# A change to a kernel

A Trainium2 kernel in Tile for eight cores. Each change is traced through the code before it is run; then its result is given, and at the end why.

## The inputs

From the reference program:

~~~python
D_MODEL = 2048
BATCH = 1
SEQ = 256
DEPTH = 1
CHUNK = 64
Q_BLOCK = 128
MLA_HEADS = 8
MLA_Q_LORA = 512
MLA_KV_LORA = 256
MLA_NOPE = 128
MLA_ROPE = 64
MLA_V = 128
ROPE_THETA = 10000.0
FOX_HEADS = 8
FOX_HEAD_DIM = 128
D_FF = 4 * D_MODEL
EPS = 1e-6
OFF_CQ = 0
OFF_CKV = OFF_CQ + MLA_Q_LORA
OFF_KR = OFF_CKV + MLA_KV_LORA
OFF_FQ = OFF_KR + MLA_ROPE
OFF_FK = OFF_FQ + FOX_HEADS * FOX_HEAD_DIM
OFF_FV = OFF_FK + FOX_HEADS * FOX_HEAD_DIM
OFF_FF = OFF_FV + FOX_HEADS * FOX_HEAD_DIM
OFF_G = OFF_FF + FOX_HEADS
D_IN = OFF_G + 2 * D_MODEL
kernel_name = "hybrid_mla_fox_gated_block"
_drawn_inputs = setup_float32
def setup_float32(seed: int = 0) -> dict:
    key = jax.random.key(0)
    ks = jax.random.split(key, 20)
    f32 = jnp.float32
    def w(k, shape, fan_in):
        return jax.random.normal(k, shape, f32) * (fan_in ** -0.5)
    def gain(k, shape):
        return 1.0 + 0.02 * jax.random.normal(k, shape, f32)
    return {
        "x": jax.random.normal(ks[0], (BATCH, SEQ, D_MODEL), f32),
        "attn_norm": gain(ks[1], (DEPTH, D_MODEL)),
        "w_in": w(ks[2], (DEPTH, D_MODEL, D_IN), D_MODEL),
        "fox_f_bias": jax.random.uniform(ks[3], (DEPTH, FOX_HEADS), f32, 1.0, 6.0),
        "q_norm": gain(ks[4], (DEPTH, MLA_Q_LORA)),
        "w_uq": w(ks[5], (DEPTH, MLA_Q_LORA, MLA_HEADS * (MLA_NOPE + MLA_ROPE)), MLA_Q_LORA),
        "kv_norm": gain(ks[6], (DEPTH, MLA_KV_LORA)),
        "w_ukv": w(ks[7], (DEPTH, MLA_KV_LORA, MLA_HEADS * (MLA_NOPE + MLA_V)), MLA_KV_LORA),
        "w_mla_branch": w(ks[8], (DEPTH, MLA_HEADS * MLA_V, D_MODEL), MLA_HEADS * MLA_V),
        "w_fox_branch": w(ks[9], (DEPTH, FOX_HEADS * FOX_HEAD_DIM, D_MODEL), FOX_HEADS * FOX_HEAD_DIM),
        "w_out": w(ks[10], (DEPTH, D_MODEL, D_MODEL), D_MODEL),
        "mlp_norm": gain(ks[11], (DEPTH, D_MODEL)),
        "w_up": w(ks[12], (DEPTH, D_MODEL, D_FF), D_MODEL),
        "w_down": w(ks[13], (DEPTH, D_FF, D_MODEL), D_FF),
        "final_norm": gain(ks[14], (D_MODEL,)),
    }
def setup_float32(seed=0):
    import zlib
    import numpy as np
    out = dict(_drawn_inputs(seed))
    spreads = {}
    factors = {'attn_norm': 8.0, 'q_norm': 8.0, 'kv_norm': 8.0, 'mlp_norm': 9.471, 'final_norm': 7.739}
    for name, (base, spread) in spreads.items():
        noise = np.random.default_rng([zlib.crc32(name.encode()), seed]).standard_normal(out[name].shape)
        drawn = base * np.exp(spread * noise) if base else spread * noise
        out[name] = __import__('jax').numpy.asarray(drawn.astype(out[name].dtype))
    for name, factor in factors.items():
        out[name] = (out[name] * factor).astype(out[name].dtype)
    return out
def setup_inputs():
    return {k: jnp.asarray(v).astype(jnp.bfloat16) for k, v in setup_float32(0).items()}
~~~

## The kernel

This version passes the check below. Lines that stand in the diff are not repeated here, as marked.

~~~python
import math
import numpy as np
import concourse.bass as bass
from concourse import mybir
BF = mybir.dt.bfloat16
HF = mybir.dt.float16
F32 = mybir.dt.float32
AF = mybir.ActivationFunctionType
OP = mybir.AluOpType
AX = mybir.AxisListType
P = 128
D = 2048
EPS = 1e-6
NEG = -1.0e30
CORES = ("core_a", "core_b", "hbm")
GROUPS = [list(range(8))]
LOGSET = "natural_log_exp_and_others"
def input_shard_spec():
    c = CORES
    return {
        "fox_f_bias": (None, c),
        "w_uq": (None, None, c),
        "w_ukv": (None, None, c),
# ... lines 24 to 29 stand in the diff
def rope_table():
    pos = np.arange(256, dtype=np.float32)
    inv = 1.0 / (10000.0 ** (np.arange(0, 64, 2, dtype=np.float32) / 64))
    ang = inv[:, None] * pos[None, :]
    cos, sin = np.cos(ang), np.sin(ang)
    t = np.zeros((64, 2, 256), np.float32)
    t[:32, 0], t[32:, 0] = cos, cos
    t[:32, 1], t[32:, 1] = -sin, sin
    return t
def kernel(tc, ins, outs):
    nc = tc.nc
    sync_dep = mybir.DependencyInfo(mybir.DependencyClass.Sync, mybir.DependencyReason.DATA)
    chain = []
    def wload(out, in_, depth=2):
        d = nc.sync.dma_start(out=out, in_=in_)
        chain.append(d)
        if len(chain) > depth:
            tc.add_manual_dep(d.ins, chain[-1 - depth].ins.name, sync_dep, reason="load window")
    rope = nc.inline_tensor(rope_table(), name="rope_table")
    out_v = outs[0].rearrange("b (t p) d -> p (b t) d", p=P)
    x_v = ins["x"].rearrange("b (t p) d -> p (b t) d", p=P)
    win = ins["w_in"].rearrange("l (k p) n -> p (l k) n", p=P)
    def kview(name):
        return ins[name].rearrange("l (k p) n -> p (l k) n", p=P)
    with (
        tc.sbuf_pool(name="sb", bufs=1) as sb,
        tc.psum_pool(name="pa", bufs=4) as pa,
        tc.psum_pool(name="pt", bufs=2) as pt,
        tc.psum_pool(name="pq", bufs=2) as pq,
    ):
        def S(name, shape, dt=BF, tag=None):
            return sb.tile(shape, dt, name=name, tag=tag or name)
        def acc():
            return pa.tile([P, 512], F32, name="acc")
        def small():
            return pq.tile([P, 512], F32, name="small")
        ident = S("ident", [P, P])
        nc.gpsimd.memset(ident[:], 0.0)
        nc.gpsimd.affine_select(out=ident[:], in_=ident[:], compare_op=OP.not_equal, fill=1.0,
                                base=0, pattern=[[-1, P]], channel_multiplier=1)
        identh = S("identh", [P, P], HF)
        nc.gpsimd.tensor_copy(identh[:], ident[:])
        nc.scalar.preload_act_table_set(LOGSET)
        pid = nc.sync.partition_id()
# ... lines 74 to 81 stand in the diff
        def wslice(name, off, tag):
            w = S(name, [P, 16, P], tag=tag)
            for i in range(2):
                wload(w[:, 8 * i : 8 * i + 8, :], win[:, 8 * i : 8 * i + 8, bass.ds(pid * 128 + off, 128)])
            return w
        wc = wslice("wc", 0, "L0")
        wuq = S("wuq", [P, 4, 192])
        wload(wuq[:], kview("w_uq"))
        wukv = S("wukv", [P, 2, 256])
        nc.sync.dma_start(out=wukv[:], in_=kview("w_ukv"))
        cs = S("cs", [64, 2, 256], F32)
        nc.sync.dma_start(out=cs[:], in_=rope[:])
        wk = wslice("wk", 1856, "L1")
        wq = wslice("wq", 832, "L2")
        wff = S("wff", [P, 16, 1])
        nc.sync.dma_start(out=wff[:], in_=win[:, :, bass.ds(pid + 3904, 1)])
        wv = wslice("wv", 2880, "L3")
        wg = [[S(f"wg{b}{i}", [P, 8, 256], tag=f"L{4 + 2 * b + i}") for i in range(2)] for b in range(2)]
        for b in (0, 1):
            for i in range(2):
                wload(wg[b][i][:], win[:, 8 * i : 8 * i + 8, bass.ds(pid * 256 + 3912 + 2048 * b, 256)])
        xc = S("xc", [P, 2, 256])
        nc.sync.dma_start(out=xc[:], in_=x_v[:, :, bass.ds(pid * 256, 256)])
        wbr = {}
        for nm in ("w_mla_branch", "w_fox_branch"):
            wbr[nm] = S(nm, [P, 8, 256])
            wload(wbr[nm][:], kview(nm))
        wo = [S(f"wo{i}", [P, 8, 256]) for i in range(2)]
        for i in range(2):
            wload(wo[i][:], kview("w_out")[:, 8 * i : 8 * i + 8, :])
# ... lines 112 to 118 stand in the diff
            for i in range(2):
                wload(wdn[j][i][:], kview("w_down")[:, 4 * i : 4 * i + 4, 512 * j : 512 * j + 512])
        ones = S("ones", [P, P])
        nc.gpsimd.memset(ones[:], 1.0)
        U = S("U", [P, 256])
        nc.gpsimd.memset(U[:], 1.0)
        nc.gpsimd.affine_select(out=U[:], in_=U[:], compare_op=OP.is_ge, fill=0.0,
                                base=0, pattern=[[1, 256]], channel_multiplier=-1)
        mfox = S("mfox", [P, P])
        nc.gpsimd.memset(mfox[:], 0.0)
        nc.gpsimd.affine_select(out=mfox[:], in_=mfox[:], compare_op=OP.is_ge, fill=NEG,
                                base=0, pattern=[[-1, P]], channel_multiplier=1)
        mmla = S("mmla", [P, P])
        nc.gpsimd.memset(mmla[:], 0.0)
        nc.gpsimd.memset(mmla[0:64, 64:128], NEG)
        roll = S("roll", [64, 64], HF)
        nc.gpsimd.tensor_copy(roll[:, 0:32], ident[0:64, 32:64])
# ... lines 136 to 144 stand in the diff
            nc.scalar.activation(tmp, in_, AF.Ln, scale=1.0 / n, bias=epst[0 : in_.shape[0], 0:1])
            nc.scalar.activation(out, tmp, AF.Exp, scale=-0.5)
        cqa = S("cqa", [P, 8, 256], HF)
        oma = S("oma", [P, 8, 256])
        ofa = S("ofa", [P, 8, 256])
        ma = [S(f"ma{t}", [P, 8, 256]) for t in range(2)]
        ha = [S(f"ha{t}", [P, 8, 256]) for t in range(2)]
# ... lines 152 to 172 stand in the diff
                                               in1=xt[t][:, 1024:2048], op0=OP.mult, op1=OP.mult, accum_out=ss2[:, 1:2])
                r = S(f"rx{t}", [P, 1], F32)
# ... lines 175 to 185 stand in the diff
                    else:
# ... lines 187 to 247 stand in the diff
                    nc.tensor.matmul(pc[:, t : t + 1], sqk[:, k, t * P : t * P + P], ones[:, 0:1], start=k == 0, stop=k == 1)
            for t in range(2):
                for k in range(4):
                    nc.tensor.matmul(pc[:, 2 + t : 3 + t], sqq[:, k, t * P : t * P + P], ones[:, 0:1], start=k == 0, stop=k == 3)
            rc = S("rc", [P, 4], F32)
            rct = S("rct", [P, 4], F32)
# ... lines 254 to 326 stand in the diff
            sp = S("sp", [P, 2], F32)
            nc.vector.tensor_scalar(sp[:], z[:], -1.0, 0.0, op0=OP.mult, op1=OP.max)
            nc.vector.tensor_tensor(sp[:], sp[:], ze[:], op=OP.add)
            sphb = S("sphb", [P, 2])
            nc.vector.tensor_copy(sphb[:], sp[:])
            sphi = S("sphi", [P, 2], F32)
            nc.vector.tensor_copy(sphi[:], sphb[:])
            splo = S("splo", [P, 2], F32)
            nc.vector.tensor_tensor(splo[:], sp[:], sphi[:], op=OP.subtract)
            lf = S("lf", [P, 2, 2, P])
# ... lines 337 to 348 stand in the diff
                nc.tensor.matmul(ps[:, 0:nk], fqT[:, t * P : t * P + P], fkT[:, 0:nk], start=True, stop=False)
                for tt in range(t + 1):
# ... lines 351 to 357 stand in the diff
                ps = acc()
                for j in range(2):
                    for k in range(16):
# ... lines 361 to 402 stand in the diff
                for k in range(16):
                    for j in range(8):
# ... lines 405 to 430 stand in the diff
                    for k in range(8):
                        nc.tensor.matmul(ps[:], uT[t][:, k, :], wdn[jj][k // 4][:, k % 4, :], start=k == 0, stop=k == 7)
                    src = ps[:].rearrange("p (s f) -> p s f", s=8)
                    if t:
                        nc.vector.tensor_scalar(part[:, :, t, :], src, r2[:, t : t + 1], None, op0=OP.mult)
                    else:
# ... lines 437 to 460 stand in the diff
~~~

## The check

Each version is built for the chip and then run in the instruction-level simulator with its race detector on. The run must end, and the outputs must be finite and agree with the reference within bounds. A version can fail by a data race, a semaphore race, a deadlock, NaN or inf, wrong values, a read of memory that it has not written, or a refusal by the build. The simulator fills memory that was never written with NaN and refuses most reads of bytes that still belong to an earlier tile. Tile gives a tile its slot at its first write; tiles of one tag take their slots in the order in which the code first writes them, while other ready work may be reordered; a deadlock over slots is found when the kernel is built.

## Change 1, to the kernel above

~~~diff
--- before.py
+++ after.py
@@ -24,6 +24,7 @@
         "w_mla_branch": (None, None, c),
         "w_fox_branch": (None, None, c),
         "w_out": (None, None, c),
+        "mlp_norm": (None, c),
         "w_up": (None, None, c),
         "w_down": (None, c, None),
     }
@@ -74,8 +75,8 @@
         xt = [S(f"xt{t}", [P, D]) for t in range(2)]
         for t in range(2):
             wload(xt[t][:], x_v[:, t, :])
-        gst = S("gst", [38, P])
-        for nm, r0, n in (("attn_norm", 0, 16), ("q_norm", 16, 4), ("kv_norm", 20, 2), ("mlp_norm", 22, 16)):
+        gst = S("gst", [24, P])
+        for nm, r0, n in (("attn_norm", 0, 16), ("q_norm", 16, 4), ("kv_norm", 20, 2), ("mlp_norm", 22, 2)):
             nc.scalar.dma_start(out=gst[r0 : r0 + n, :], in_=ins[nm].rearrange("l (k p) -> (l k) p", p=P))
         fb = S("fb", [P, 1])
         nc.scalar.dma_start(out=fb[:], in_=ins["fox_f_bias"].broadcast_to((P, 1)))
@@ -112,7 +113,7 @@
         wup = [S(f"wup{i}", [P, 2, 1024]) for i in range(8)]
         for i in range(8):
             wload(wup[i][:], kview("w_up")[:, 2 * i : 2 * i + 2, :])
-        gfr = S("gfr", [1, D])
+        gfr = S("gfr", [1, D], tag="cs")
         nc.sync.dma_start(out=gfr[:], in_=ins["final_norm"].rearrange("(o d) -> o d", o=1))
         wdn = [[S(f"wdn{j}{i}", [P, 4, 512], tag=f"L{2 * j + i}") for i in range(2)] for j in range(4)]
         for j in range(4):
@@ -136,9 +137,6 @@
         nc.gpsimd.tensor_copy(roll[:, 32:64], ident[0:64, 0:32])
         ident2 = S("ident2", [P, P])
         nc.gpsimd.tensor_tensor(ident2[:], ident[:], ident[:], op=OP.add)
-        pidp = nc.gpsimd.partition_id()
-        selm = S("selm", [P, 64])
-        nc.gpsimd.tensor_copy(selm[:], ident[:, bass.ds((pidp % 2) * 64, 64)])
         epst = S("epst", [P, 1], F32)
         nc.gpsimd.memset(epst[:], EPS)
         def rsqrt_mean(out, in_, n, tmp):
@@ -152,21 +150,22 @@
         ssa = [S(f"ssa{t}", [P, 8, 1], F32) for t in range(2)]
         da = [S(f"da{j}", [P, 8, P]) for j in range(4)]
         h3a = [S(f"h3a{j}", [P, 8, P]) for j in range(4)]
-        shared = [cqa, oma, ofa, ma[0], ma[1], ha[0], ha[1], ssa[0], ssa[1]] + da + h3a
-        with tc.collective(replica_groups=GROUPS, shared_outs=[s[:] for s in shared], sems=len(shared)) as cc:
+        hra = S("hra", [P, 8, 512])
+        shared = [cqa, oma, ofa, ma[0], ma[1], ha[0], ha[1], ssa[0], ssa[1]] + da + h3a + [hra]
+        E = mybir.EngineType
+        with tc.manual_schedule(engines={E.PE, E.DVE, E.Activation, E.Pool, E.SP}), tc.collective(replica_groups=GROUPS, shared_outs=[s[:] for s in shared], sems=len(shared)) as cc:
             slot = {id(s): cc.sems[i] for i, s in enumerate(shared)}
             def gather(dst, src):
                 inc = cc.remote_dma_broadcast_einops(dst[:], src[:], remote_sem=slot[id(dst)], repeat="R p f -> S p R f")
                 cc.wait_inc(slot[id(dst)], inc, acquire=[dst[:]])
-            gps = pt.tile([P, 38], BF, name="tp")
-            nc.tensor.transpose(gps[:], gst[:], ident[0:38, 0:38])
-            g = S("g", [P, 38], F32)
-            nc.vector.tensor_copy(g[:], gps[:])
+            gps = pt.tile([P, 24], BF, name="tp")
+            nc.tensor.transpose(gps[:], gst[:], ident[0:24, 0:24])
+            g = S("g", [P, 24], F32)
             xT = S("xT", [P, 16, 256], HF, tag="W1")
             junk = S("junk", [P, 1024])
             junk2 = S("junk2", [P, 1024])
-            rx = []
-            for t in range(2):
+            xn = [S(f"xn{t}", [P, D], HF, tag=f"X{t}") for t in range(2)]
+            def x_norm(t):
                 ss2 = S(f"ss2{t}", [P, 2], F32)
                 nc.scalar.activation(junk[:], xt[t][:, 0:1024], AF.Square, accum_out=ss2[:, 0:1])
                 nc.vector.scalar_tensor_tensor(out=junk2[:], in0=xt[t][:, 1024:2048], scalar=1.0,
@@ -175,11 +174,10 @@
                 rt = S(f"rxt{t}", [P, 1], F32)
                 nc.vector.tensor_tensor(r[:], ss2[:, 0:1], ss2[:, 1:2], op=OP.add)
                 rsqrt_mean(r[:], r[:], D, rt[:])
-                rx.append(r)
-            for t in range(2):
-                xn = S(f"xn{t}", [P, D], HF, tag=f"X{t}")
                 for hh in range(2):
-                    nc.vector.tensor_scalar(xn[:, 1024 * hh : 1024 * hh + 1024], xt[t][:, 1024 * hh : 1024 * hh + 1024], rx[t][:, 0:1], None, op0=OP.mult)
+                    sl = slice(1024 * hh, 1024 * hh + 1024)
+                    nc.vector.tensor_scalar(xn[t][:, sl], xt[t][:, sl], r[:, 0:1], None, op0=OP.mult)
+            def x_transpose(t):
                 for k0, n, eng in ((0, 8, 0), (8, 2, 0), (10, 6, 1)):
                     if eng:
                         tp = pt.tile([P, 8, P], HF, name="tp")
@@ -187,61 +185,101 @@
                         tp = pq.tile([P, 8, P], HF, name="small")
                     for k in range(n):
                         kk = k0 + k
-                        nc.tensor.transpose(tp[:, k, :], xn[:, kk * P : kk * P + P], identh[:])
+                        nc.tensor.transpose(tp[:, k, :], xn[t][:, kk * P : kk * P + P], identh[:])
                     dst = xT[:, k0 : k0 + n, t * P : t * P + P]
                     if eng:
                         for k in range(n):
                             nc.scalar.mul(dst[:, k, :], tp[:, k, :], g[:, k0 + k : k0 + k + 1])
                     else:
                         nc.vector.tensor_tensor(dst, tp[:, 0:n, :], g[:, k0 : k0 + n].unsqueeze(2).broadcast_to((P, n, P)), op=OP.mult)
-            ps = acc()
-            for k in range(16):
-                nc.tensor.matmul(ps[:, 0:256], wc[:, k, :], xT[:, k, :], start=k == 0, stop=k == 15)
+            x_norm(0)
+            nc.vector.tensor_copy(g[:], gps[:])
+            x_norm(1)
+            x_transpose(0)
+            x_transpose(1)
+            def proj_T(w):
+                ps = acc()
+                for k in range(16):
+                    nc.tensor.matmul(ps[:, 0:256], w[:, k, :], xT[:, k, :], start=k == 0, stop=k == 15)
+                return ps
+            def warm(n):
+                ps = small()
+                for _ in range(n):
+                    nc.tensor.matmul(ps[:], ident[:], junk2[:, 0:512], start=True, stop=True)
+            ps = proj_T(wc)
             cqm = S("cqm", [P, 256], HF)
             nc.vector.tensor_copy(cqm[:], ps[:, 0:256])
             gather(cqa, cqm)
             wuqs = S("wuqs", [P, 4, 256], HF)
             for k in range(4):
                 nc.vector.tensor_scalar(wuqs[:, k, 0:192], wuq[:, k, :], g[:, 16 + k : 17 + k], 1.0 / math.sqrt(192.0), op0=OP.mult, op1=OP.mult)
-                nc.vector.tensor_copy(wuqs[:, k, 192:224], wuqs[:, k, 160:192])
-                nc.vector.tensor_copy(wuqs[:, k, 224:256], wuqs[:, k, 128:160])
+            nc.vector.tensor_copy(wuqs[:, :, 192:224], wuqs[:, :, 160:192])
+            nc.vector.tensor_copy(wuqs[:, :, 224:256], wuqs[:, :, 128:160])
             wukvs = S("wukvs", [P, 2, 256], HF)
             for k in range(2):
                 nc.vector.tensor_scalar(wukvs[:, k, :], wukv[:, k, :], g[:, 20 + k : 21 + k], None, op0=OP.mult)
-            def attend(name, t, ps, sc, v, oT):
-                nk = P * (t + 1)
-                nmx = S(f"nmx{name}{t}", [P, 1], F32)
-                nc.vector.reduce_max(out=nmx[:], in_=ps[:, 0:nk], axis=AX.X, negate=True)
-                rs = S(f"rs{name}{t}", [P, 1], F32)
-                p = S(f"p{name}{t}", [P, 256])
-                if sc is not None:
-                    nc.vector.tensor_tensor(nmx[:], nmx[:], sc, op=OP.mult)
-                    nc.scalar.activation(p[:, 0:nk], ps[:, 0:nk], AF.Exp, bias=nmx[:, 0:1], scale=sc, accum_out=rs[:])
-                else:
-                    nc.scalar.activation(p[:, 0:nk], ps[:, 0:nk], AF.Exp, bias=nmx[:, 0:1], accum_out=rs[:])
-                ri = S(f"ri{name}{t}", [P, 1], F32)
-                nc.vector.reciprocal(ri[:], rs[:])
-                dg = S(f"dg{name}{t}", [P, P])
-                nc.vector.tensor_scalar(dg[:], ident[:], ri[:, 0:1], None, op0=OP.mult)
-                pps = small()
-                for kb in range(t + 1):
-                    nc.tensor.matmul(pps[:, kb * P : kb * P + P], p[:, kb * P : kb * P + P], dg[:], start=True, stop=True)
-                pT = S(f"pT{name}{t}", [P, 256])
-                nc.vector.tensor_copy(pT[:, 0:nk], pps[:, 0:nk])
-                ops = small()
-                for kb in range(t + 1):
-                    nc.tensor.matmul(ops[:, 0:P], v[:, kb, :], pT[:, kb * P : kb * P + P], start=kb == 0, stop=kb == t)
-                nc.scalar.copy(oT[:, t * P : t * P + P], ops[:, 0:P])
+            fbf = S("fbf", [P, 1], F32)
+            nc.vector.tensor_copy(fbf[:], fb[:])
+            fkT = S("fkT", [P, 256], HF)
+            ps = proj_T(wk)
+            nc.vector.tensor_copy(fkT[:], ps[:, 0:256])
+            class Head:
+                def __init__(self, name, v, oT, sc=None):
+                    self.name, self.v, self.oT, self.sc = name, v, oT, sc
+                    self.ps, self.p, self.rs, self.dg, self.pps, self.pT, self.ops = {}, {}, {}, {}, {}, {}, {}
+                def soft(self, t):
+                    n, ps, nk = self.name, self.ps[t], P * (t + 1)
+                    nmx = S(f"nmx{n}{t}", [P, 1], F32)
+                    rs = S(f"rs{n}{t}", [P, 1], F32)
+                    p = S(f"p{n}{t}", [P, 256])
+                    nc.vector.reduce_max(out=nmx[:], in_=ps[:, 0:nk], axis=AX.X, negate=True)
+                    if self.sc is not None:
+                        sc = self.sc[t]
+                        nc.vector.tensor_tensor(nmx[:], nmx[:], sc, op=OP.mult)
+                        nc.scalar.activation(p[:, 0:nk], ps[:, 0:nk], AF.Exp, bias=nmx[:, 0:1], scale=sc, accum_out=rs[:])
+                    else:
+                        nc.scalar.activation(p[:, 0:nk], ps[:, 0:nk], AF.Exp, bias=nmx[:, 0:1], accum_out=rs[:])
+                    self.p[t], self.rs[t] = p, rs
+                def diag(self, t):
+                    n = self.name
+                    ri = S(f"ri{n}{t}", [P, 1], F32)
+                    nc.vector.reciprocal(ri[:], self.rs[t][:])
+                    dg = S(f"dg{n}{t}", [P, P])
+                    nc.vector.tensor_scalar(dg[:], ident[:], ri[:, 0:1], None, op0=OP.mult)
+                    self.dg[t] = dg
+                def trans(self, t):
+                    pps = pt.tile([P, 512], F32, name="tp")
+                    for kb in range(t + 1):
+                        nc.tensor.matmul(pps[:, kb * P : kb * P + P], self.p[t][:, kb * P : kb * P + P], self.dg[t][:], start=True, stop=True)
+                    self.pps[t] = pps
+                def evac(self, t):
+                    nk = P * (t + 1)
+                    pT = S(f"pT{self.name}{t}", [P, 256])
+                    nc.vector.tensor_copy(pT[:, 0:nk], self.pps[t][:, 0:nk])
+                    self.pT[t] = pT
+                def pv(self, t):
+                    ops = small()
+                    for kb in range(t + 1):
+                        nc.tensor.matmul(ops[:, 0:P], self.v[:, kb, :], self.pT[t][:, kb * P : kb * P + P], start=kb == 0, stop=kb == t)
+                    nc.scalar.copy(self.oT[:, t * P : t * P + P], ops[:, 0:P])
             sqk = S("sqk", [P, 2, 256])
             nc.scalar.activation(sqk[:], cqa[:, 4:6, :], AF.Square)
             sqq = S("sqq", [P, 4, 256])
             nc.vector.tensor_tensor(sqq[:], cqa[:, 0:4, :], cqa[:, 0:4, :], op=OP.mult)
-            ps = small()
+            psk = acc()
             for k in range(2):
-                nc.tensor.matmul(ps[:, 0:256], ones[:], sqk[:, k, :], start=k == 0, stop=k == 1)
+                nc.tensor.matmul(psk[:, 0:256], wukvs[:, k, 0:128], cqa[:, 4 + k, :], start=k == 0, stop=k == 1)
+            psr = acc()
+            nc.tensor.matmul(psr[0:64, 0:256], roll[:], cqa[0:64, 6, :], start=True, stop=True)
+            psq = acc()
+            for k in range(4):
+                nc.tensor.matmul(psq[:, 0:256], wuqs[:, k, 0:128], cqa[:, k, :], start=k == 0, stop=k == 3)
+            psb = small()
+            for k in range(2):
+                nc.tensor.matmul(psb[:, 0:256], ones[:], sqk[:, k, :], start=k == 0, stop=k == 1)
             rkvb = S("rkvb", [P, 256], F32)
             rkvt = S("rkvt", [P, 256], F32)
-            rsqrt_mean(rkvb[:], ps[:, 0:256], 256, rkvt[:])
+            rsqrt_mean(rkvb[:], psb[:, 0:256], 256, rkvt[:])
             pc = small()
             for t in range(2):
                 for k in range(2):
@@ -254,73 +292,64 @@
             nc.scalar.activation(rct[:, 0:2], pc[:, 0:2], AF.Ln, scale=1.0 / 256, bias=epst[:, 0:1])
             nc.scalar.activation(rct[:, 2:4], pc[:, 2:4], AF.Ln, scale=1.0 / 512, bias=epst[:, 0:1])
             nc.scalar.activation(rc[:], rct[:], AF.Exp, scale=-0.5)
-            ps = acc()
-            for k in range(2):
-                nc.tensor.matmul(ps[:, 0:256], wukvs[:, k, 0:128], cqa[:, 4 + k, :], start=k == 0, stop=k == 1)
-            knT = S("knT", [P, 256], HF)
-            nc.vector.tensor_tensor(knT[:], ps[:, 0:256], rkvb[:], op=OP.mult)
-            ps = small()
-            nc.tensor.matmul(ps[0:64, 0:256], roll[:], cqa[0:64, 6, :], start=True, stop=True)
+            psa = [acc(), small()]
+            for i in range(2):
+                for k in range(4):
+                    nc.tensor.matmul(psa[i][0:64, 0:256], wuqs[:, k, 128 + 64 * i : 192 + 64 * i], cqa[:, k, :], start=k == 0, stop=k == 3)
             ka = S("ka", [64, 256], F32)
             nc.vector.tensor_tensor(ka[:], cqa[0:64, 6, :], cs[:, 0, :], op=OP.mult)
             kb_ = S("kb_", [64, 256], F32)
-            nc.vector.tensor_tensor(kb_[:], ps[0:64, 0:256], cs[:, 1, :], op=OP.mult)
+            nc.vector.tensor_tensor(kb_[:], psr[0:64, 0:256], cs[:, 1, :], op=OP.mult)
             krT = S("krT", [64, 256], HF)
-            nc.gpsimd.tensor_tensor(krT[:], ka[:], kb_[:], op=OP.add)
-            ps = acc()
-            for k in range(4):
-                nc.tensor.matmul(ps[:, 0:256], wuqs[:, k, 0:128], cqa[:, k, :], start=k == 0, stop=k == 3)
+            nc.vector.tensor_tensor(krT[:], ka[:], kb_[:], op=OP.add)
             qnT = S("qnT", [P, 256], HF)
-            nc.scalar.copy(qnT[:], ps[:, 0:256])
-            ps = acc()
-            for k in range(4):
-                nc.tensor.matmul(ps[0:64, 0:256], wuqs[:, k, 128:192], cqa[:, k, :], start=k == 0, stop=k == 3)
+            nc.scalar.copy(qnT[:], psq[:, 0:256])
+            knT = S("knT", [P, 256], HF)
+            nc.vector.tensor_tensor(knT[:], psk[:, 0:256], rkvb[:], op=OP.mult)
             qa = S("qa", [64, 256], F32)
-            nc.vector.tensor_tensor(qa[:], ps[0:64, 0:256], cs[:, 0, :], op=OP.mult)
-            ps = acc()
-            for k in range(4):
-                nc.tensor.matmul(ps[0:64, 0:256], wuqs[:, k, 192:256], cqa[:, k, :], start=k == 0, stop=k == 3)
+            nc.vector.tensor_tensor(qa[:], psa[0][0:64, 0:256], cs[:, 0, :], op=OP.mult)
             qb = S("qb", [64, 256], F32)
-            nc.vector.tensor_tensor(qb[:], ps[0:64, 0:256], cs[:, 1, :], op=OP.mult)
+            nc.vector.tensor_tensor(qb[:], psa[1][0:64, 0:256], cs[:, 1, :], op=OP.mult)
             qrT = S("qrT", [64, 256], HF)
-            nc.gpsimd.tensor_tensor(qrT[:], qa[:], qb[:], op=OP.add)
+            nc.vector.tensor_tensor(qrT[:], qa[:], qb[:], op=OP.add)
             mv = S("mv", [P, 2, P])
-            for t in range(2):
-                ps = acc()
+            psv = small()
+            for t in range(2):
                 for k in range(2):
-                    nc.tensor.matmul(ps[:, 0:P], cqa[:, 4 + k, t * P : t * P + P], wukvs[:, k, 128:256], start=k == 0, stop=k == 1)
-                nc.vector.tensor_scalar(mv[:, t, :], ps[:, 0:P], rc[:, t : t + 1], None, op0=OP.mult)
+                    nc.tensor.matmul(psv[:, t * P : t * P + P], cqa[:, 4 + k, t * P : t * P + P], wukvs[:, k, 128:256], start=k == 0, stop=k == 1)
+            for t in range(2):
+                nc.scalar.mul(mv[:, t, :], psv[:, t * P : t * P + P], rc[:, t : t + 1])
             omT = S("omT", [P, 256])
+            M = Head("m", mv, omT, [rc[:, 2 + t : 3 + t] for t in range(2)])
             for t in range(2):
                 nk = P * (t + 1)
                 ps = acc()
                 nc.tensor.matmul(ps[:, 0:nk], qnT[:, t * P : t * P + P], knT[:, 0:nk], start=True, stop=False)
                 nc.tensor.matmul(ps[:, 0:nk], qrT[:, t * P : t * P + P], krT[:, 0:nk], start=False, stop=False)
                 nc.tensor.matmul(ps[:, t * P : nk], ident[:], mmla[:], start=False, stop=True)
-                attend("m", t, ps, rc[:, 2 + t : 3 + t], mv, omT)
+                M.ps[t] = ps
+            M.soft(0)
+            M.soft(1)
+            M.diag(0)
+            M.diag(1)
+            psfq = proj_T(wq)
+            M.trans(0)
+            M.evac(0)
+            M.trans(1)
+            M.evac(1)
+            M.pv(0)
+            M.pv(1)
             gather(oma, omT)
-            fkT = S("fkT", [P, 256], HF)
-            ps = acc()
-            for k in range(16):
-                nc.tensor.matmul(ps[:, 0:256], wk[:, k, :], xT[:, k, :], start=k == 0, stop=k == 15)
-            nc.vector.tensor_copy(fkT[:], ps[:, 0:256])
             fqT = S("fqT", [P, 256], HF)
-            ps = acc()
-            for k in range(16):
-                nc.tensor.matmul(ps[:, 0:256], wq[:, k, :], xT[:, k, :], start=k == 0, stop=k == 15)
-            nc.scalar.mul(fqT[:], ps[:, 0:256], 1.0 / math.sqrt(128.0))
-            fv = S("fv", [P, 2, P])
-            z = S("z", [P, 2], F32)
+            nc.scalar.mul(fqT[:], psfq[:, 0:256], 1.0 / math.sqrt(128.0))
             fps = small()
             for t in range(2):
                 for k in range(16):
                     nc.tensor.matmul(fps[:, t : t + 1], xT[:, k, t * P : t * P + P], wff[:, k, :], start=k == 0, stop=k == 15)
-            fbf = S("fbf", [P, 1], F32)
-            nc.vector.tensor_copy(fbf[:], fb[:])
+            z = S("z", [P, 2], F32)
             nc.vector.tensor_scalar(z[:], fps[:, 0:2], fbf[:, 0:1], None, op0=OP.add)
             za = S("za", [P, 2], F32)
-            nc.vector.tensor_scalar(za[:], z[:], -1.0, None, op0=OP.mult)
-            nc.vector.tensor_tensor(za[:], za[:], z[:], op=OP.min)
+            nc.vector.scalar_tensor_tensor(out=za[:], in0=z[:], scalar=-1.0, in1=z[:], op0=OP.mult, op1=OP.min)
             ze = S("ze", [P, 2], F32)
             nc.scalar.activation(ze[:], za[:], AF.Exp)
             nc.scalar.activation(ze[:], ze[:], AF.Ln, bias=1.0)
@@ -337,12 +366,13 @@
             for t in range(2):
                 nc.vector.tensor_scalar(lf[:, t, 0, :], ones[:], sphi[:, t : t + 1], None, op0=OP.mult)
                 nc.vector.tensor_scalar(lf[:, t, 1, :], ones[:], splo[:, t : t + 1], None, op0=OP.mult)
-            for t in range(2):
-                ps = acc()
+            fv = S("fv", [P, 2, P])
+            psv = acc()
+            for t in range(2):
                 for k in range(16):
-                    nc.tensor.matmul(ps[:, 0:P], xT[:, k, t * P : t * P + P], wv[:, k, :], start=k == 0, stop=k == 15)
-                nc.vector.tensor_copy(fv[:, t, :], ps[:, 0:P])
+                    nc.tensor.matmul(psv[:, t * P : t * P + P], xT[:, k, t * P : t * P + P], wv[:, k, :], start=k == 0, stop=k == 15)
             ofT = S("ofT", [P, 256])
+            F = Head("f", fv, ofT)
             for t in range(2):
                 nk = P * (t + 1)
                 ps = acc()
@@ -351,7 +381,18 @@
                     for hl in range(2):
                         nc.tensor.matmul(ps[:, tt * P : nk], lf[:, tt, hl, :], U[:, 0 : nk - tt * P], start=False, stop=False)
                 nc.tensor.matmul(ps[:, t * P : nk], ident[:], mfox[:], start=False, stop=True)
-                attend("f", t, ps, None, fv, ofT)
+                F.ps[t] = ps
+            F.soft(0)
+            F.soft(1)
+            nc.vector.tensor_copy(fv[:].rearrange("p t d -> p (t d)"), psv[:, 0:256])
+            F.diag(0)
+            F.diag(1)
+            F.trans(0)
+            F.evac(0)
+            F.trans(1)
+            F.evac(1)
+            F.pv(0)
+            F.pv(1)
             gather(ofa, ofT)
             th = [S(f"th{b}", [P, 2, 2, P]) for b in range(2)]
             for b in (0, 1):
@@ -361,42 +402,62 @@
                         nc.tensor.matmul(ps[:, j * 256 : j * 256 + 256], wg[b][k // 8][:, k % 8, j * P : j * P + P], xT[:, k, :], start=k == 0, stop=k == 15)
                 nc.scalar.activation(th[b][:].rearrange("p t j q -> p j t q"), ps[:].rearrange("p (j t q) -> p j t q", j=2, t=2), AF.Tanh, scale=0.5)
             nc.scalar.preload_act_table_set(LOGSET)
-            m2 = [S(f"m2{t}", [P, 256]) for t in range(2)]
-            tmp = [[S(f"tmp{t}{b}", [P, 256]) for b in range(2)] for t in range(2)]
-            for t in range(2):
-                for b, nm, oall in ((0, "w_mla_branch", oma), (1, "w_fox_branch", ofa)):
-                    ps = acc()
-                    for j in range(2):
-                        for hd in range(8):
-                            nc.tensor.matmul(ps[:, j * P : j * P + P], wbr[nm][:, hd, j * P : j * P + P], oall[:, hd, t * P : t * P + P], start=hd == 0, stop=hd == 7)
-                    nc.vector.scalar_tensor_tensor(out=tmp[t][b][:], in0=th[b][:, t].rearrange("p j q -> p (j q)"), scalar=1.0, in1=ps[:, 0:256], op0=OP.add, op1=OP.mult)
+            m2 = [S(f"m2{t}", [P, 256], tag=f"pm{t}") for t in range(2)]
+            tmp = [[S(f"tmp{t}{b}", [P, 256], tag=("krT", "qnT", "knT", "qrT")[2 * t + b]) for b in range(2)] for t in range(2)]
+            def branch(b, t):
+                nm, oall = (("w_mla_branch", oma), ("w_fox_branch", ofa))[b]
+                ps = acc()
+                for j in range(2):
+                    for hd in range(8):
+                        nc.tensor.matmul(ps[:, j * P : j * P + P], wbr[nm][:, hd, j * P : j * P + P], oall[:, hd, t * P : t * P + P], start=hd == 0, stop=hd == 7)
+                nc.vector.scalar_tensor_tensor(out=tmp[t][b][:], in0=th[b][:, t].rearrange("p j q -> p (j q)"), scalar=1.0, in1=ps[:, 0:256], op0=OP.add, op1=OP.mult)
+            branch(0, 0)
+            branch(0, 1)
+            for t in range(2):
+                branch(1, t)
                 nc.vector.tensor_tensor(m2[t][:], tmp[t][0][:], tmp[t][1][:], op=OP.add)
                 gather(ma[t], m2[t])
             hT = [S(f"hT{t}", [P, 256]) for t in range(2)]
+            hg = [S(f"hg{t}", [P, 256]) for t in range(2)]
+            hsq = [S(f"hsq{t}", [P, 256]) for t in range(2)]
+            pso = []
             for t in range(2):
                 ps = acc()
                 for j in range(2):
                     nc.tensor.matmul(ps[:, j * P : j * P + P], xc[:, t, j * P : j * P + P], ident2[:], start=j == 0, stop=False, skip_group_check=True)
+                pso.append(ps)
+            warm(8)
+            for t in range(2):
+                ps = pso[t]
                 for j in range(2):
                     for k in range(16):
                         nc.tensor.matmul(ps[:, j * P : j * P + P], wo[k // 8][:, k % 8, j * P : j * P + P], ma[t][:, k // 2, (k % 2) * P : (k % 2) * P + P],
                                          start=False, stop=k == 15, skip_group_check=True)
-                nc.vector.tensor_scalar(hT[t][:], ps[:, 0:256], 0.5, None, op0=OP.mult)
-                gather(ha[t], hT[t])
-                hsq = S(f"hsq{t}", [P, 256])
-                nc.scalar.activation(hsq[:], ps[:, 0:256], AF.Square, scale=0.5)
-                pc = small()
-                for j in range(2):
-                    nc.tensor.matmul(pc[:, 0:1], hsq[:, j * P : j * P + P], ones[:, 0:1], start=j == 0, stop=j == 1)
-                ssm = S(f"ssm{t}", [P, 1], F32)
-                nc.vector.tensor_copy(ssm[:], pc[:, 0:1])
-                gather(ssa[t], ssm)
-            for k in range(16):
-                w = wup[k // 2][:, k % 2, :]
-                if k % 4 == 3:
-                    nc.scalar.mul(w, w, g[:, 22 + k : 23 + k])
-                else:
-                    nc.vector.tensor_scalar(w, w, g[:, 22 + k : 23 + k], None, op0=OP.mult)
+                for j in range(2):
+                    nc.vector.tensor_scalar(hg[t][:, j * P : j * P + P], ps[:, j * P : j * P + P], g[:, 22 + j : 23 + j], 0.5, op0=OP.mult, op1=OP.mult)
+                gather(ha[t], hg[t])
+                nc.scalar.mul(hT[t][:], ps[:, 0:256], 0.5)
+                nc.scalar.activation(hsq[t][:], ps[:, 0:256], AF.Square, scale=0.5)
+            pc = small()
+            ssm = [S(f"ssm{t}", [P, 1], F32) for t in range(2)]
+            for t in range(2):
+                for j in range(2):
+                    nc.tensor.matmul(pc[:, t : t + 1], hsq[t][:, j * P : j * P + P], ones[:, 0:1], start=j == 0, stop=j == 1)
+            for t in range(2):
+                nc.vector.tensor_copy(ssm[t][:], pc[:, t : t + 1])
+                gather(ssa[t], ssm[t])
+            htk = S("htk", [P, 512], tag="sqk")
+            tp = pt.tile([P, 8, P], BF, name="tp")
+            for t in range(2):
+                for j in range(2):
+                    nc.tensor.transpose(tp[:, 2 * t + j, :], hT[t][:, j * P : j * P + P], ident[:])
+            nc.vector.tensor_copy(htk[:], tp[:, 0:4, :].rearrange("p a b -> p (a b)"))
+            gfb = S("gfb", [P, D], tag="w_mla_branch")
+            for i in range(4):
+                ps = small()
+                nc.tensor.matmul(ps[:], ones[0:1, :], gfr[:, 512 * i : 512 * i + 512], start=True, stop=True)
+                nc.scalar.copy(gfb[:, 512 * i : 512 * i + 512], ps[:])
+            warm(4)
             uT = [S(f"uT{t}", [P, 8, P]) for t in range(2)]
             for t in range(2):
                 pss = [acc(), acc()]
@@ -405,26 +466,19 @@
                         nc.tensor.matmul(pss[j // 4][:, (j % 4) * P : (j % 4) * P + P], wup[k // 2][:, k % 2, j * P : j * P + P], ha[t][:, k // 2, (k % 2) * P : (k % 2) * P + P],
                                          start=k == 0 and j % 4 == 0, stop=k == 15, skip_group_check=True)
                 for i in range(2):
-                    rl = S(f"rl{t}{i}", [P, 512])
+                    rl = S(f"rl{t}{i}", [P, 512], tag=("ka", "kb_", "qa", "qb")[2 * t + i])
                     nc.scalar.activation(rl[:], pss[i][:], AF.Relu)
                     nc.vector.tensor_tensor(uT[t][:, 4 * i : 4 * i + 4, :].rearrange("p a b -> p (a b)"), rl[:], pss[i][:], op=OP.mult)
+            gather(hra, htk)
             r2 = S("r2", [P, 2], F32)
             for t in range(2):
                 nc.vector.tensor_reduce(out=r2[:, t : t + 1], in_=ssa[t][:].rearrange("p r o -> p (r o)"), axis=AX.X, op=OP.add)
             nc.vector.tensor_scalar(r2[:], r2[:], 1.0 / D, EPS, op0=OP.mult, op1=OP.add)
             nc.vector.reciprocal(r2[:], r2[:])
-            hres = [S(f"hres{t}", [P, 4, P]) for t in range(2)]
-            for t in range(2):
-                v = ha[t][:].rearrange("p (a b) (j q) -> p a (b j) q", a=4, j=2)
-                nc.gpsimd.tensor_copy(hres[t][:], v[:, :, bass.ds(pidp // 2, 1), :].rearrange("p a o q -> p (a o) q"))
-            gfb = S("gfb", [P, D], tag="w_mla_branch")
-            for i in range(4):
-                ps = small()
-                nc.tensor.matmul(ps[:], ones[0:1, :], gfr[:, 512 * i : 512 * i + 512], start=True, stop=True)
-                nc.scalar.copy(gfb[:, 512 * i : 512 * i + 512], ps[:])
             fss = S("fss", [P, 2, 4], F32)
             O = [S(f"O{t}", [P, D], tag=f"xt{t}") for t in range(2)]
-            for jj in range(4):
+            hrv = hra[:].rearrange("p (a b) (t c f) -> p a t b c f", a=4, t=2, f=64)
+            def down(jj):
                 part = S(f"part{jj}", [P, 8, 2, 64], tag=f"X{jj % 2}")
                 for t in range(2):
                     ps = acc()
@@ -437,24 +491,41 @@
                         nc.scalar.mul(part[:, :, t, :], src, r2[:, t : t + 1])
                 inc = cc.remote_dma_broadcast_einops(da[jj][:], part[:].rearrange("p s t f -> p s (t f)"), remote_sem=slot[id(da[jj])], rearrange="R P S F -> S P R F")
                 cc.wait_inc(slot[id(da[jj])], inc, acquire=[da[jj][:]])
+            def reduce(jj):
                 ps = small()
-                for t in range(2):
-                    nc.tensor.matmul(ps[:, t * 64 : t * 64 + 64], hres[t][:, jj, :], selm[:], start=t == 0, stop=False, skip_group_check=True)
                 for r in range(8):
-                    nc.tensor.matmul(ps[:, 0:P], ident[:], da[jj][:, r, :], start=False, stop=r == 7, skip_group_check=True)
+                    nc.tensor.matmul(ps[:, 0:P], ident[:], da[jj][:, r, :], start=r == 0, stop=r == 7)
                 h3 = S(f"h3{jj}", [P, P])
                 nc.vector.tensor_copy(h3[:], ps[:, 0:P])
                 gather(h3a[jj], h3)
+            def finish(jj):
                 for t in range(2):
-                    src = h3a[jj][:].rearrange("p r (t f) -> p t r f", t=2)[:, t]
-                    nc.scalar.activation(junk[:, 0:512].rearrange("p (r f) -> p r f", r=8), src, AF.Square, accum_out=fss[:, t, jj : jj + 1])
-                    nc.vector.tensor_tensor(O[t][:, 512 * jj : 512 * jj + 512].rearrange("p (r f) -> p r f", r=8), src,
-                                            gfb[:, 512 * jj : 512 * jj + 512].rearrange("p (r f) -> p r f", r=8), op=OP.mult)
+                    src = h3a[jj][:].rearrange("p (b c) (t f) -> p t b c f", b=2, t=2)[:, t]
+                    hs = S(f"hs{jj}{t}", [P, 512], tag=("rkvb", "rkvt")[t])
+                    for b in range(2):
+                        nc.vector.tensor_tensor(hs[:, 256 * b : 256 * b + 256].rearrange("p (c f) -> p c f", c=4), src[:, b], hrv[:, jj, t, b], op=OP.add)
+                    nc.scalar.activation(junk[:, 0:512], hs[:], AF.Square, accum_out=fss[:, t, jj : jj + 1])
+                    nc.vector.tensor_tensor(O[t][:, 512 * jj : 512 * jj + 512], hs[:], gfb[:, 512 * jj : 512 * jj + 512], op=OP.mult)
+            down(0)
+            down(1)
+            reduce(0)
+            down(2)
+            reduce(1)
+            finish(0)
+            down(3)
+            reduce(2)
+            finish(1)
+            warm(5)
+            reduce(3)
+            finish(2)
+            finish(3)
             rf = S("rf", [P, 2], F32)
             rft = S("rft", [P, 2], F32)
             nc.vector.tensor_reduce(out=rf[:], in_=fss[:], axis=AX.X, op=OP.add)
             rsqrt_mean(rf[:], rf[:], D, rft[:])
             Of = S("Of", [P, 2, D], tag="W1")
             for t in range(2):
-                nc.vector.tensor_scalar(Of[:, t, :], O[t][:], rf[:, t : t + 1], None, op0=OP.mult)
-                nc.scalar.dma_start(out=out_v[:, t, :], in_=Of[:, t, :])
+                for i in range(2):
+                    sl = slice(1024 * i, 1024 * i + 1024)
+                    nc.vector.tensor_scalar(Of[:, t, sl], O[t][:, sl], rf[:, t : t + 1], None, op0=OP.mult)
+                    nc.sync.dma_start(out=out_v[:, t, sl], in_=Of[:, t, sl])
~~~

### Trace

1. The diff, hunk by hunk.
 - Spec: `mlp_norm` becomes sharded, 256 values per core.
 - `gst` goes from 38 to 24 rows, with `mlp_norm` in rows 22 and 23.
 - `gfr` (4096 B) takes tag `cs` (2048 B).
 - `pidp` and `selm` go.
 - `hra` [P,8,512] is added as shared buffer 18, and a `manual_schedule` over five engines is added.
 - x norm and transposes become functions; `proj_T` and `warm` are added.
 - `attend` becomes `Head`, with `pps` in pool `pt`; the MLA matmuls are hoisted; `krT` and `qrT` adds move to the Vector engine.
 - FoX: `psv` holds both token halves and `za` is fused.
 - Branches: `m2` on tags `pm0`/`pm1`, `tmp` on `krT`, `qnT`, `knT`, `qrT`.
 - Output projection: `hg` carries the gain, `hT` the plain residual, `htk` its transpose on tag `sqk`; `wup` scaling goes.
 - MLP: `rl` on `ka`, `kb_`, `qa`, `qb`; `hres` goes; `down`/`reduce`/`finish` are interleaved; `hs` uses `rkvb`/`rkvt`; output DMAs are split on `nc.sync`.

2. Gain rows. 16+4+2+2 = 24, and `gst[22:24]` is the last slice. The transpose uses `ident[0:24, 0:24]` and gives [128,24]; output and input are both bf16. Is `g` read before its copy? `nc.vector.tensor_copy(g[:], gps[:])` precedes `x_transpose(0)`, its first reader. Indices used are 0..15, 16..19, 20..21 and `22 + j` with j = 0, 1. All are in range.

3. Does the MLP gain land on the right features? `ps[:, j*P : j*P+P]` holds features pid*256 + 128j + partition, tokens on the free axis. `g[:, 22+j]` is the core's own `mlp_norm` shard in the same order, since `xc` also uses `pid * 256`. `hg = ps * g * 0.5` goes into `ha`, so `wup` needs no scaling. The sum of squares comes from ungained `ps` through `hsq` with scale 0.5. `r2` = 1/(mean+eps) matches relu squared. The algebra holds.

4. Residual layout. `tp[:, 2*t+j, q]` is token 128t+p, feature 128j+q, so `htk` column = 256t+128j+q and `hra[p, R, ...]` is core R's 256 features. `hrv` splits R = 2a+b and column = 256t+64c+f; the feature is 512a+256b+64c+f. `h3a[jj]` holds feature 512jj + 64r + f with r = 4b+c, that is 512jj+256b+64c+f. First: jj=0,t=0,b=0 reads R=0. Middle: jj=2,t=1,b=1 reads R=5, feature 1280. Last: jj=3,t=1,b=1 reads R=7. All match, and the columns of `hs` match `gfb`'s slice. Before, the residual was added once in total through `selm`; now it is added once in `finish` and no longer in `reduce`, whose first matmul is now `start=r == 0`. Correct.

5. Who fills `hra` before `finish(0)`? `gather(hra, htk)` stands before `down(0)`, and its `cc.wait_inc(..., acquire=[dst[:]])` covers `hra`. Its semaphore is `slot[id(hra)]`; `sems=len(shared)` is now 18, one per buffer, each used for one exchange. No two exchanges share a count.

6. Can fixed engine order starve a PSUM slot? `acc` has 4.
 - `wc`, `wk`, `psk`, `psr` are the first four; `psq` needs `cqm`'s copy and `psa[0]` needs the `fkT` copy, both earlier on the Vector queue than the waits that depend on them.
 - M scores need slots freed by `kb_`, `qnT`, `knT`, `qa`, all issued before.
 - `psfq`, FoX `psv` and two F scores are four live at most; M scores were freed by `soft`. `psv` is read after `F.soft(1)`, which needs only F scores.
 - The `th` accumulators follow. `pso` holds two, freed by `hg`, `hT`, `hsq`; then `pss` uses two per t.
 No cycle appears.

7. `small` has 2. `psb` is read by the Ln, `pc` by `rct`, both on the Scalar engine before `qnT`; `psa[1]` takes `psb`'s place. `psv` then takes `pc`'s place. `ops` waits for `psa[1]` (`qb`) and `psv` (`mv`), both ahead of the exponentials. `warm` tiles have only matmul accessors, so they release when the matmuls end. Four `gfb` tiles are drained by `nc.scalar.copy` in turn.

8. `tp` has 2. `gps` plus one `tp` in each `x_transpose`: the second waits for `gps`, released by the `g` copy already issued. `trans(0)`, `evac(0)`, `trans(1)`, `evac(1)` alternate. The `pps` tile is 512 fp32 = 2048 B, one bank. Closed.

9. Accumulation bits. By the Trainium skill's page on PSUM, a first matmul clears the bits of the whole bank on its quadrants but keeps the data. In `psv` and `pc` all matmuls of one column group finish before the next group starts, so nothing later adds to the cleared columns. `pso` keeps one start per bank, j=0, and j=1 overwrites clear bits; `warm(8)` writes another tile's bank.

10. Does `gfr` on tag `cs` block something needed to free `cs`? `cs` is last read by `qb`. Behind `gfr`'s DMA among the printed `nc.sync` lines are `wdn` loads, used only in `down`, and the output DMAs. Loads needed by `qb` (among them `xt`, `wc`, `wk`, `wuq`, `wukv`, `cs`) come earlier, as do `wup` and `wo`. `wdn` tags L0..L7 wait on `wc`, `wk`, `wq`, `wv`, `wg`, none of which waits for `wdn`. Would a remote send queued on SP sit behind `wdn`? That would be a cycle through `oma`/`ofa`, but the issuing engine of `cc` is not printed and the Trainium skill does not say; nothing shown puts it there.

11. SBUF tag reuse.
 - `rl` 1024 B in `ka` (256 fp32), `hs` 1024 B in `rkvb`, `htk` 1024 B in `sqk`, `tmp` 512 B in fp16 tiles, `m2` 512 B in `pm`: equal sizes.
 - Last readers (`krT`, `qrT`, `knT`, the Exp that reads `rkvt`, M scores, `M.trans`, `pc`) are issued long before.
 - `part2` on X0 waits for `part0`'s send, made in `down(0)`; `part3` likewise for `down(1)`.
 - `hs` in jj+1 waits for the Square and product of jj, issued before.
 - `gfb` waits for `branch(0,*)`; `Of` waits for `xT`, last read by `th`.
 Space: +8192 (`hra`) +1024 (`hg`), against −2048 (`gfr`, net), −2048 (`hres`), −2048 (`tmp`), −1024 (`m2`), −4096 (`rl`): a net fall.

12. Operands. `warm` reads `junk2[:, 0:512]`, filled by `x_norm` with finite squares. `za` computes min(−z, z), as before. The `wuqs` batch copies move columns 160:192 and 128:160 into 192:256 after all four k are scaled, without overlap. Gpsimd touches no PSUM in the new lines. In the add of `hs` both inputs start at partition 0, so the quadrant hazard of the Trainium skill's VectorE page is absent. `hg` and `hT` read one bank from two engines; Tile orders same-bank accesses.

13. Output. `Of` halves are written before each `nc.sync.dma_start` of the same slice, and four slices cover [2,2048]. `fss` columns 0..3 for both t are all written by the four `finish` calls before the reduction.

14. Weighing: no printed line gives a fault. The riskiest new access is the read of `hrv` in `finish`, closed by the wait inside `gather(hra, htk)` and the index match of step 4. What remains is the fixed order against slot-waiting loads on SP, where the printed lines show no cycle. The forecast is a pass.

Verdict before the run: it passes the check (chance of passing: 77 in 100).

### Result

The version passed the check.

## Why change 1 passed

A near version deadlocked:

~~~text
concourse.bass_interp.DeadlockException: Deadlock detected!
Tile sqq_379 (needed by I-380, InstTensorTensor from kernel.py::268) is waiting for a slot of tag 'sqq' (without tag= or offset=, a tile's tag is its name) of pool 'sb' (bufs=1); all of that tag's slots are held by gfr_181.
Tile wdn10_185 (needed by I-193, InstDMACopy from kernel.py::45) is waiting for a slot of tag 'L2' of pool 'sb' (bufs=1); all of that tag's slots are held by wq_139.
Tile wdn11_186 (needed by I-194, InstDMACopy from kernel.py::45) is waiting for a slot of tag 'L3' of pool 'sb' (bufs=1); all of that tag's slots are held by wv_144.
[cut]
~~~

From that version to this one:

~~~diff
--- before.py
+++ after.py
@@ -114,5 +114,5 @@
         for i in range(8):
             wload(wup[i][:], kview("w_up")[:, 2 * i : 2 * i + 2, :])
-        gfr = S("gfr", [1, D], tag="sqq")
+        gfr = S("gfr", [1, D], tag="cs")
         nc.sync.dma_start(out=gfr[:], in_=ins["final_norm"].rearrange("(o d) -> o d", o=1))
         wdn = [[S(f"wdn{j}{i}", [P, 4, 512], tag=f"L{2 * j + i}") for i in range(2)] for j in range(4)]
~~~

`gfr` shares a one-slot tag, so the danger is who takes the slot first and whether its release depends on the other tile. The deciding rule, stated with the check, is that tiles of one tag are first written in code order.

Here `nc.sync.dma_start(out=cs[:], in_=rope[:])` precedes the DMA into `gfr`, so `cs` goes first. The last reader of `cs` is the `qb` multiply with `cs[:, 1, :]`. Among the printed lines, its operands come from loads issued before `gfr`'s DMA, and nothing it needs reads `gfr`. The slot is freed, `gfr` is loaded, and the later `gfb` matmuls can read it.

The near version differs only in `tag="sqq"`. There `gfr`'s load stands before the multiply that first writes `sqq`, so `gfr` takes the slot. The message says so: `sqq_379` waits and the slot is "held by gfr_181". `gfr` is released only by `nc.tensor.matmul(ps[:], ones[0:1, :], gfr[...` for `gfb`, behind the `pc` matmuls that read `sqq` in the fixed PE order. `gfb` also takes the slot of `w_mla_branch`, whose branch matmuls need `oma`, which depends on `sqq` through `rc`. That closes the cycle. The waits of `wdn10_185` and `wdn11_186` on `wq_139` and `wv_144` likely follow from it, since those weights' readers come later.

Before the change `gfr` had its own tag.

On a chip. No chip run of this version is shown, and a pass in the simulator leaves that open.

The trace in hindsight. The forecast was right. Step 10 decided it: it asked whether `gfr` on `cs` blocks anything needed to free `cs`, and closed it with the `qb` read and the loads issued earlier. Its list of earlier loads includes `cs`, so it has `cs` first in the slot, which is what separates the two versions. The last step ranked `hrv` as the riskiest access instead.

One clause of step 10 is false: a send queued on SP behind the `wdn` loads would not make a cycle through `oma`/`ofa`. Those loads wait for the readers of `wc`, `wk`, `wq`, `wv` and `wg`, none of which needs `oma` or `ofa`; the exchange that such a cycle would pass through is `cqa`, which the MLA scores ahead of `psfq` need. Step 11's sums recount to +9216 against −11264, a net fall of 2048 bytes among the items listed.

Step 10's doubt about the engine that issues the remote sends rested on something that no shown line states; the result shows no deadlock from it in this build and run.

To carry over. When a change puts a preloaded tile on another tile's one-slot tag, find which is first written in code order, then check that nothing needed by the first tile's last reader depends on the second tile. A preload that goes first must not be released only by work that needs the tile waiting behind it.
